# A change to a kernel

A Trainium2 kernel in raw Bass. Each change is traced through the code before it is run; then its result is given, and at the end why.

## The inputs

From the reference program:

~~~python
D_MODEL = 1024
BATCH = 1
SEQ = 512
DEPTH = 1
DEC_BATCH = 1
DEC_SEQ = 32
PAST_LEN = 128
CHUNK = 64
N_HEADS = D_MODEL // 128
HEAD_DIM = 64
V_DIM = 2 * HEAD_DIM
QK_WIDTH = N_HEADS * 2 * HEAD_DIM
V_WIDTH = N_HEADS * V_DIM
ROT_DIM = HEAD_DIM // 4
ROPE_THETA = 500000.0
ATTN_SCALE = HEAD_DIM ** -0.5
Q_BLOCK = 128
POOL_WINDOWS = (2, 4, 8, 16)
N_POOL_GROUPS = 4
POOL_WIDTH = D_MODEL // 2
POOL_GROUP_DIM = POOL_WIDTH // N_POOL_GROUPS
POOL_BUF = max(POOL_WINDOWS) - 1
N_EXPERT_GROUPS = 4
EXPERTS_PER_GROUP = 4
N_EXPERTS = N_EXPERT_GROUPS * EXPERTS_PER_GROUP
EXPERT_TOP_K = 2
EXPERT_HIDDEN = D_MODEL // 2
IN_WIDTH = POOL_WIDTH + 2 * QK_WIDTH + V_WIDTH + 2 * D_MODEL
IN_SPLITS = (POOL_WIDTH, POOL_WIDTH + QK_WIDTH, POOL_WIDTH + 2 * QK_WIDTH, POOL_WIDTH + 2 * QK_WIDTH + V_WIDTH)
RMS_EPS = 1e-6
kernel_name = 'hybrid_pool_diffattn_hiermoe_stream_step'
~~~

The reference program's inputs, by name, type and shape:

~~~text
x_prompt: float32 [1, 512, 1024]
x_sample: float32 [1, 32, 1024]
cache_k: float32 [1, 1, 128, 8, 128]
cache_v: float32 [1, 1, 128, 8, 128]
state_pool: float32 [1, 1, 15, 512]
norm_mix_g: float32 [1, 1024]
w_in: float32 [1, 1024, 5632]
b_gate: float32 [1, 2048]
lambda_q1: float32 [1, 64]
lambda_k1: float32 [1, 64]
lambda_q2: float32 [1, 64]
lambda_k2: float32 [1, 64]
subln_g: float32 [1, 128]
pool_w: float32 [1, 4, 128, 128]
pool_scale: float32 [1, 512]
w_pool_branch: float32 [1, 512, 1024]
w_attn_branch: float32 [1, 1024, 1024]
w_out: float32 [1, 1024, 1024]
norm_ffn_g: float32 [1, 1024]
w_router_group: float32 [1, 1024, 4]
b_router_group: float32 [1, 4]
w_router_expert: float32 [1, 4, 1024, 4]
b_router_expert: float32 [1, 4, 4]
w_expert_gate: float32 [1, 16, 1024, 512]
w_expert_up: float32 [1, 16, 1024, 512]
w_expert_down: float32 [1, 16, 512, 1024]
final_norm_g: float32 [1024]
~~~

## The kernel

This version passes the check below. Parts that the changes do not touch are left out, as marked.

~~~python
import math
from contextlib import ExitStack
import concourse.bass as bass
import numpy as np
from concourse import mybir
F32 = mybir.dt.float32
F32R = mybir.dt.float32r
I32 = mybir.dt.int32
ALU = mybir.AluOpType
ACT = mybir.ActivationFunctionType
AX = mybir.AxisListType
P = 128
D = 1024
# ... lines 14 to 17 left out
NT = 5
LAST = P - DEC
HEADS, HD, CHUNK = 8, 64, 64
ORDER = (0, 1, 2, 4, 3)
# ... lines 22 to 27 left out
EXPERTS, EG, EPG, HID = 16, 4, 4, 512
Q0, GATE0 = POOLW, POOLW + 3 * D
NEG = -1e30
CLAMP, SQ_SCALE, MAP_SCALE = 2.0 ** 100, 2.0 ** -40, 2.0 ** -9
TILES_PER_EXPERT = -(-TOK // P)
ROWS = TILES_PER_EXPERT * EXPERTS
TILE_COLS = TILES_PER_EXPERT + 1
TAIL = 2
# ... lines 36 to 40 left out
RA, S, RM = 4, 4, 24
C_ID, C_COS, C_SIN, C_INV, C_TRI, C_ONE = 0, 128, 288, 448, 508, 636
C_IOTA, C_VAL, C_LIST, C_STEP, C_TILE, C_NONE, C_SLOT, C_W = (
    764, 780, 785, 795, 799, 805, 806, 934)
def constants():
    c = np.zeros((P, C_W), np.float32)
    c[:, C_ID:C_ID + P] = np.eye(P)
    pos = np.arange(NT * P).reshape(NT, P)
    pos[4] = np.concatenate([np.arange(SEQ - LAST, SEQ), PAST + np.arange(DEC)])
# ... lines 50 to 72 left out
def build(nc, a, o):
    base0 = nc.sbuf_base
    base0 = (base0 + 63) // 64 * 64
    K = 1024
    ends = [0]
    def at(name, off, shape, dt=F32):
        n = int(np.prod(shape[1:])) * 4
        ends[0] = max(ends[0], off + n)
        return nc.alloc_sbuf_tensor_at(name, shape, dt, offset=base0 + off)
    def region(off):
        pos = [off]
        def take(name, shape, dt=F32):
# ... lines 85 to 87 left out
        take.pos = pos
        return take
    with ExitStack() as ctx:
        sem = lambda n: ctx.enter_context(nc.semaphore(n))
# ... lines 92 to 95 left out
        cst = small("cst", [P, C_W])
# ... lines 97 to 105 left out
        rsx = small("rsx", [P, NT])
# ... lines 107 to 117 left out
        rb = small("rb", [P, EG + EXPERTS])
# ... lines 119 to 123 left out
        keep = small("keep", [P, NT])
# ... lines 125 to 128 left out
        HR = 58 * K + 64
# ... lines 130 to 169 left out
        slot_hot = at("slot_hot", r3.pos[0], [P, 2, NT, P], F32R)
# ... lines 171 to 176 left out
        oht = r3("oht", [P, 2, NT, EXPERTS])
# ... lines 178 to 187 left out
        gate = at("gate", 170 * K, [P, KD, TOK])
        rawA = at("rawA", 187 * K, [P, RA, SLOT])
        rawM = at("rawM", 99 * K, [P, RM, SLOT])
        r5 = region(195 * K)
        h2T = r5("h2T", [P, KD, P])
        lg = r5("lg", [P, NT, EG + EXPERTS])
        ra = [r5(f"ra{i}", [P, NT, EXPERTS]) for i in range(4)]
        chosen = r5("chosen", [P, 2, NT, EXPERTS])
        pk = r5("pk", [P, 2, NT])
        pj = r5("pj", [P, 2, NT])
        ge = r5("ge", [P, 2, NT, TILE_COLS])
# ... lines 199 to 209 stand in the diff
        sq15 = at("sq15", 167 * K, [P, D])
        gb = at("gb", 203 * K, [P, D])
        rot = at("rot", 203 * K, [P, 4, 160])
        fin = at("fin", 203 * K + 160, [P, NT, HEADS])
        clamped = at("clamped", 96 * K + 256, [P, NT, P])
        ckv = at("ckv", 203 * K + 3584, [P, 2, P])
        stt = at("stt", 116 * K, [16, POOLW])
        pst = at("pst", 203 * K, [P, 2, POOLW])
        assert ends[0] + base0 <= nc.sbuf_usable_end, (ends[0], base0, nc.sbuf_usable_end)
        ps = ctx.enter_context(nc.psum_tensor("ps", [P, 8, 512], F32))
        h2d = nc.dram_tensor("h2_rows", [TOK, D], F32, kind="Internal").ap()
        acc_rows = nc.dram_tensor("sum_rows", [TOK, D], F32, kind="Internal").ap()
        id_in, cst_in, w_small, rows_in = sem("id_in"), sem("cst_in"), sem("w_small"), [sem(f"rows_in{t}") for t in range(NT)]
        raw_in = [sem(f"raw_in{i}") for i in range(RA)]
        raw_h = [sem(f"raw_head{i}") for i in range(RA)]
        hi_done, lo_done, mm_done = sem("hi_done"), sem("lo_done"), sem("mm_done")
        dch, ach = sem("dve_chain"), sem("act_chain")
        ms_done, rt_done, xn_done, xt_mm, xt_hi, xt_lo = (sem(n) for n in (
            "ms_done", "root_done", "xn_done", "xt_mm", "xt_hi", "xt_lo"))
        st_in, st_mm, st_ev, pad_done = sem("state_in"), sem("state_mm"), sem("state_ev"), sem("pad_done")
        last_mm, ws_act, ws_dve, pool_done, dh_done, dl_done = (sem(n) for n in (
            "last_mm", "ws_act", "ws_dve", "pool_done", "pool_hi", "pool_lo"))
        out_done, lam_s, lam_e, lam_done = sem("out_done"), sem("lam_sums"), sem("lam_exp"), sem("lam_done")
        acc_mm, acc_ev, rope_done, vhi_done, vlo_done, ckv_in, kv_out = (sem(n) for n in (
            "acc_mm", "acc_ev", "rope_done", "vhi_done", "vlo_done", "ckv_in", "kv_out"))
        tr_mm, tr_hi, tr_lo, sc_mm, nb_done, exp_done, am_done, ta_mm, ath_done, atl_done, av_mm, av_ev = (
            sem(n) for n in ("tr_mm", "tr_hi", "tr_lo", "sc_mm", "nb_done", "exp_done", "am_done", "ta_mm",
                             "ath_done", "atl_done", "av_mm", "av_ev"))
        sq_done, cl_done, an_done, at_mm, at_hi, at_lo = sem("sq_done"), sem("clamp_done"), sem("an_done"), sem("at_mm"), sem("at_hi"), sem("at_lo")
        ab_sum, ab_hi, ab_lo, o_mm, o_ev = (sem(n) for n in (
            "ab_sum", "ab_hi", "ab_lo", "o_mm", "o_ev"))
        gb_in, h2_done, h2_mm, h2_ev, lg_mm, gd_done, ge_done, sel_done, pos_mm, hot_done, ls_mm, id_done, xg_clear = (
            sem(n) for n in ("gain_in", "h2_done", "h2_mm", "h2_ev", "lg_mm", "gd_done", "ge_done",
                             "sel_done", "pos_mm", "hot_done", "list_mm", "id_done", "xg_clear"))
        eps_done, warm_chain, dec_done = sem("eps_done"), sem("warm_chain"), sem("dec_done")
        cum_done, gb_mm, gb_ev, gate_done = sem("cum_done"), sem("gate_mm"), sem("gate_ev"), sem("gate_done")
        sp_go, pl_mm, pa_half, part_mm = sem("sp_go"), sem("pool_map"), sem("pool_branch_half"), sem("gate_part")
        m_raw = [sem(f"m_raw{i}") for i in range(RM)]
        m_hi, m_lo, m_mm, p_go, xg_mm, xg_hi, xg_lo = (sem(n) for n in (
            "m_hi", "m_lo", "m_mm", "pool_go", "xg_mm", "xg_hi", "xg_lo"))
        si_done, hid_done, hid_mm, hid_hi, hid_lo, y_ev = (sem(n) for n in (
            "silu_done", "hid_done", "hid_mm", "hid_hi", "hid_lo", "y_ev"))
        g_in = [sem(f"gather_in{i}") for i in range(2)]
        y_out = [sem(f"y_out{i}") for i in range(2)]
        Y0 = (3 * 16, 2 * 16)
        EXTRA = (ROWS - EXPERTS) // 2
        LAST_SQUARES = 3 * NT + 4
# ... lines 257 to 262 stand in the diff
        acc_in, wgt_done, lw_mm, lw_done = sem("acc_in"), sem("wgt_done"), sem("lw_mm"), sem("lw_done")
        y15_sum, rs15, y15_done = sem("last_sum"), sem("last_scale"), sem("last_done")
        g_ch, s_ch = sem("gather_copy"), sem("scatter_copy")
        id_m = cst[:, C_ID:C_ID + P]
        col = lambda t: slice(P * t, P * t + P) if t < 4 else slice(TOK - P, TOK)
        w_in = a["w_in"][0]
        def columns(w, c0, rows0, rows=4):
# ... lines 270 to 298 left out
        def keys_at(t):
            return slice(PLACE[t], PLACE[t] + (P * (t + 1) if t < 4 else 2 * P))
        FINAL = (4, 0, 1, 2, 3)
        AT_BANKS = (4, 6, 4, 6, 4)
        TOKEN_PARTS = (slice(0, 2 * P), slice(2 * P, TOK))
        LAST_TILE = ORDER[-1]
        HALVES = (slice(0, HD), slice(HD, P))
# ... lines 306 to 312 stand in the diff
                return 512 if n == jobs[MAP][2][0] else SLOT
            return WH if n < GB0 else SLOT
        def later_source(n):
            if n < AB0:
                m, q = divmod(n - GB0, 2)
                return columns(w_in, GATE0 + D + 256 * m, 4 * q)
            if n < O0:
# ... lines 320 to 344 left out
        def _(sp):
            xp, xs = a["x_prompt"][0], a["x_sample"][0]
            sp.dma_start(x[:, 0, :], xp[0:P]).then_inc(rows_in[0], 16)
            def load(n, src):
                if n >= RA:
                    sp.wait_ge(lo_done, n - RA + 1)
                sp.dma_start(raw_view(n, src), src).then_inc(raw_in[n % RA], 16)
# ... lines 352 to 359 left out
            sp.dma_start(cst[:, P:C_W], a["cst"][:, P:C_W]).then_inc(cst_in, 16)
# ... lines 361 to 366 left out
            sp.dma_start(wr[:, :, 0:EG], a["w_router_group"][0].rearrange("(k p) g -> p k g", p=P)).then_inc(w_small, 16)
# ... lines 368 to 371 left out
            sp.dma_start(rb[:, 0:EG], a["b_router_group"][0].partition_broadcast(P)).then_inc(w_small, 16)
            sp.dma_start(rb[:, EG:20], a["b_router_expert"][0].rearrange("g e -> (g e)").partition_broadcast(P)).then_inc(w_small, 16)
# ... lines 374 to 420 left out
            for n in range(GB0 + 4, O0):
                src = later_source(n)
                load(n, src)
            sp.wait_ge(an_done, 1)
            sp.dma_start(gb[:], a["norm_ffn_g"][0].partition_broadcast(P)).then_inc(gb_in, 16)
# ... lines 426 to 440 left out
            early = [4] + list(range(9, RM - 2))
# ... lines 442 to 458 left out
            sp.wait_ge(h2_done, NT)
            for par in range(2):
                sp.wait_ge(y_out[par], Y0[par])
# ... lines 462 to 464 left out
            sp.dma_start(gb[:], a["final_norm_g"].partition_broadcast(P)).then_inc(gb_in, 16)
# ... lines 466 to 474 left out
            more = sp.value_load(over[0:1, 0:1], min_val=0, max_val=1)
            with sp.If(more > 0):
                with sp.Fori(0, (ROWS - EXPERTS) // 2) as eh:
                    first = sp.snap((2 * eh) % EXPERTS)
# ... lines 479 to 483 left out
            sp.wait_ge(y_out[0], 16 * pairs + Y0[0])
# ... lines 485 to 494 left out
            sp.wait_ge(y_out[1], 16 * pairs + Y0[1] + 16)
        @block.gpsimd
        def _(pool):
# ... lines 498 to 506 left out
            def scatter(i, ip, par, c=None):
# ... lines 508 to 513 left out
                pool.wait_ge(y_out[1 - par], 16 * ip + Y0[1 - par] + 16 * par)
                pool.sem_inc(p_go, 1)
                pool.indirect_dma_start(acc_rows[:, :], bass.IndirectOffsetOnAxis(ap=ydn[:, par:par + 1], axis=0),
                                        yb[:, par, :], None, bounds_check=TOK - 1, oob_is_err=False,
                                        compute_op=ALU.add).then_inc(y_out[par], 16)
            pool.wait_ge(norm_row, 16)
            pool.partition_broadcast(gb[:], gb[0:1, :]).then_inc(gb_in, 16)
            for i, t in enumerate(ORDER):
# ... lines 522 to 527 stand in the diff
                else:
                    pool.dma_start(h2d[SEQ:TOK], hb[LAST:P, i % 2, :]).then_inc(y_out[i % 2], 16)
            pool.wait_ge(xg_clear, 1)
            for par in range(2):
                pool.wait_ge(y_out[par], Y0[par])
            pool.wait_ge(id_done, 1)
            for par in range(2):
# ... lines 535 to 537 left out
            more = pool.value_load(over[0:1, 0:1], min_val=0, max_val=1)
# ... lines 539 to 557 left out
            pool.wait_ge(y_out[0], 16 * ip + Y0[0] + 16)
# ... lines 559 to 571 left out
            pool.indirect_dma_start(o["y_prompt"][0], bass.IndirectOffsetOnAxis(ap=idi[:, ROWS - 1:ROWS], axis=0),
                                    yb[:, 0, :], None, bounds_check=SEQ - 1, oob_is_err=False).then_inc(y_out[1], 16)
            pool.indirect_dma_start(o["y_sample"][0], bass.IndirectOffsetOnAxis(ap=ids[:], axis=0),
                                    yb[:, 0, :], None, bounds_check=DEC - 1, oob_is_err=False).then_inc(y_out[1], 16)
# ... lines 576 to 578 left out
        def _(act):
            def hi(n, w=None):
# ... lines 581 to 595 left out
                nc.scalar.activation(split_slot(n)[0][:, 0:w], rawA[:, n % RA, 0:w], ACT.Copy).then_inc(hi_done, 1)
# ... lines 597 to 601 left out
            def root(rows, t, scratch, done, src=x):
                roots[0] += 1
                nc.scalar.activation(scratch, src[rows, t, :], ACT.Square, accum_out=rsx[rows, t:t + 1]).then_inc(ach, 1)
                act.wait_ge(ach, roots[0])
# ... lines 606 to 613 left out
            act.dma_start(gb[0:1, :], a["norm_mix_g"]).then_inc(norm_row, 16)
            act.dma_start(cst[:, C_ID:C_ID + P], a["cst"][:, C_ID:C_ID + P]).then_inc(id_in, 16)
# ... lines 616 to 620 left out
            def rows_hi(t):
# ... lines 622 to 626 left out
                nc.scalar.activation(hTh[:, :, c0:c0 + n0].rearrange("p (b k) n -> p b k n", b=2), v,
                                     ACT.Copy).then_inc(xt_hi, 1)
# ... lines 629 to 641 left out
            nc.scalar.activation(U[:, :, BUF + SEQ:US], ps[:, 6, :].rearrange("p (g n) -> p g n", g=4)[:, :, 0:BUF],
                                 ACT.Copy).then_inc(st_ev, 1)
# ... lines 644 to 646 left out
            for j, (stage, i, chunks) in enumerate(jobs):
# ... lines 648 to 659 left out
                if stage == "u":
                    early, late = (ps[:, b + 2 * h:b + 2 * h + 2, :] for h in range(2))
# ... lines 662 to 664 left out
                    nc.scalar.activation(U[:, 2 * i:2 * i + 2, US:UW], late[:, :, n1:n1 + DEC], ACT.Copy).then_inc(ws_act, 1)
                elif stage == "gA":
# ... lines 667 to 670 left out
                    if i == 0:
                        act.wait_ge(pool_done, 1)
                        nc.scalar.activation(ddh[:], dd[:], ACT.Copy).then_inc(dh_done, 1)
# ... lines 674 to 704 left out
            def output(g, i):
                for c, t in enumerate(GROUPS[i]):
# ... lines 707 to 709 left out
                    scale = rinv[:, i % 2, c, 0:1]
# ... lines 711 to 713 left out
            def probs_hi(g, i):
                act.wait_ge(ta_mm, NGR * g + i + 1)
                nc.scalar.activation(ath[:], ps[:, 7, :].rearrange("p (k n) -> p k n", k=4), ACT.Copy).then_inc(ath_done, 1)
# ... lines 717 to 728 left out
            def attend(g, nxt, early=None, last=False):
# ... lines 730 to 735 left out
                nc.scalar.activation(vh[:, NT, :], ckv[:, 1, :], ACT.Copy).then_inc(vhi_done, 1)
                act.wait_ge(tr_mm, 2 * g + 1)
                nc.scalar.activation(qh[:, 0:SEQ], ps[:, 5, :], ACT.Copy)
                nc.scalar.activation(kh[:], ps[:, 6, :], ACT.Copy).then_inc(tr_hi, 1)
                act.wait_ge(tr_mm, 2 * g + 2)
                nc.scalar.activation(qh[:, SEQ:TOK], ps[:, 7, LAST:P], ACT.Copy)
                nc.scalar.activation(kth[:], ps[:, 7, P:3 * P], ACT.Copy).then_inc(tr_hi, 1)
                nxt(3)
                nxt(4)
                first = isinstance(g, int) and g == 0
# ... lines 746 to 770 left out
            def gate_block(b):
# ... lines 772 to 775 left out
                nc.scalar.activation(gate[:, b, :].rearrange("p (h n) -> p h n", h=2),
                                     ps[:, 2 * (b % 2):2 * (b % 2) + 2, 0:HALF], ACT.Copy).then_inc(gb_ev, 1)
# ... lines 778 to 781 left out
            def head(h, w_next=WH):
                n = H0 + 4 * h
                first = isinstance(h, int) and h == 1
# ... lines 785 to 790 left out
                attend(h - 1, lambda k: hi_head(k % 4, n + k, h + k // 4, WH if k == 3 else w_next),
                       early=lambda: evacuate(h, (0,)))
# ... lines 793 to 816 left out
            nc.scalar.activation(rsa[:], rsa[:], ACT.Sqrt, scale=1.0 / P).then_inc(rt_done, 1)
            split_to(AB0 + 1)
            def gate_part(b, h):
# ... lines 820 to 824 left out
                nc.scalar.activation(gate[:, b, tc], ps[:, 2 * (b % 2) + h, 0:tc.stop - tc.start], ACT.Copy).then_inc(gb_ev, 1)
            for b in (6, 7):
                gate_part(b, 0)
            for t in range(NT):
# ... lines 829 to 834 left out
                nc.scalar.activation(hTh[:, :, c0:c0 + n0].rearrange("p (b k) n -> p b k n", b=2), v,
                                     ACT.Copy, scale=sbg[:, 0:1]).then_inc(at_hi, 1)
# ... lines 837 to 841 left out
            for m in range(4):
                split_to(AB0 + 2 * m + (4 if m < 3 else 5))
                for b in ((slice(2 * m, 2 * m + 2),) if m < 3 else (slice(6, 7), slice(7, 8))):
                    act.wait_ge(ab_sum, m + 1 if m < 3 else b.stop - 3)
                    nc.scalar.activation(mh[:, b, :], mA[:, b, :], ACT.Copy).then_inc(ab_hi, 1)
            nc.scalar.activation(decm_hi, mA[:, :, SEQ:TOK], ACT.Copy).then_inc(ab_hi, 1)
            split_to(NCH - 1)
            def m_hi_split(n, par, c, rnd, first=False):
                slot = 12 * par + c
                act.wait_ge(m_raw[slot], 16 * (rnd + 1))
                if first:
                    act.wait_ge(o_mm, NT if c < 2 else 2 * NT)
# ... lines 854 to 859 stand in the diff
                act.wait_ge(o_ev, s + 1)
                roots[0] += 1
                nc.scalar.activation(rsq[:, 512 * (s % 2):512 * (s % 2) + 512], x[:, t, hs], ACT.Square, scale=D ** -0.5,
                                     accum_out=ssx[:, t, m:m + 1]).then_inc(ach, 1)
                act.wait_ge(h2_mm, s + 1)
                if s >= 2:
                    act.wait_ge(lg_mm, s - 1)
                elif s == 0:
                    act.wait_ge(lo_done, NCH)
                nc.scalar.activation(h2T[:, 4 * (s % 2):4 * (s % 2) + 4, :],
                                     ps[:, 4 + s % 2, :].rearrange("p (k n) -> p k n", k=4), ACT.Copy).then_inc(h2_ev, 1)
                if m:
                    act.wait_ge(ach, roots[0])
                    act.wait_ge(eps_added, 1)
# ... lines 874 to 880 stand in the diff
            def first_rows_hi():
                for b in range(2):
                    act.wait_ge(xg_mm, b + 1)
                    nc.scalar.activation(xh[:, 4 * b:4 * b + 4, :], ps[:, 2 + b, :].rearrange("p (k n) -> p k n", k=4),
                                         ACT.Copy).then_inc(xg_hi, 1)
            def rows_hi(i, par):
                act.wait_ge(xg_mm, i + 2)
                nc.scalar.activation(xh[:].rearrange("p (b k) n -> p b k n", b=2),
                                     ps[:, 2:4, :].rearrange("p b (k n) -> p b k n", k=4), ACT.Copy).then_inc(xg_hi, 1)
            def item(ip, par, row=None, final=False):
                i = 2 * ip + par
                n0 = 24 * ip + 12 * par
                row = bass.ds(i, 1) if row is None else slice(row, row + 1)
                def ahead(c):
# ... lines 895 to 905 left out
                for half in range(2):
# ... lines 907 to 911 left out
                    nc.scalar.activation(hh[:, 2 * half:2 * half + 2, :],
                                         ps[:, 4, 256 * half:256 * half + 256].rearrange("p (k n) -> p k n", k=2),
                                         ACT.Copy).then_inc(hid_hi, 1)
# ... lines 915 to 921 left out
                act.wait_ge(y_out[par], Y0[par] + 16 * ip)
                act.wait_ge(lw_done, 1)
                for b in range(2):
                    nc.scalar.activation(yb[:, par, 512 * b:512 * b + 512], ps[:, 5 + b, :], ACT.Copy,
                                         scale=lw[:, row]).then_inc(y_ev, 1)
            act.sem_inc(y_ev, 1)
            act.wait_ge(id_done, 1)
            more = act.value_load(over[0:1, 0:1], min_val=0, max_val=1)
# ... lines 930 to 933 left out
            def finish(ip):
# ... lines 935 to 937 left out
                def final_square(j):
# ... lines 939 to 942 left out
                    nc.scalar.activation(fsq[r, j % 2, :], fy[r, t, :], ACT.Square, accum_out=rsx[r, t:t + 1]).then_inc(ach, 1)
                    squared[j] = roots[0]
                def final_root(j):
                    t = FINAL[j]
                    r = every if t < 4 else slice(LAST, P)
                    act.wait_ge(ach, squared[j])
                    nc.scalar.activation(rsx[r, t:t + 1], rsx[r, t:t + 1], ACT.Sqrt, scale=1.0 / D, bias=eps[r]).then_inc(f_rt, 1)
# ... lines 950 to 957 left out
                for b in range(2):
# ... lines 959 to 961 left out
                    nc.scalar.activation(sq15[:, hs], yb[:, 1, hs], ACT.Square, accum_out=sum15[:, b:b + 1]).then_inc(ach, 1)
                last = roots[0]
                act.wait_ge(f_rt, 2)
                final_square(3)
                act.wait_ge(ach, last)
                act.wait_ge(rs15, 1)
                nc.scalar.activation(root15[:], sum15[:, 1:2], ACT.Sqrt, scale=1.0 / D, bias=sum15[:, 0:1]).then_inc(f_rt, 1)
# ... lines 969 to 981 left out
        def _(dve):
            V = nc.vector
            links = [0]
            def link(ins, base=0):
                links[0] += 1
                ins.then_inc(dch, 1)
                dve.wait_ge(dch, base + links[0])
# ... lines 989 to 1150 left out
            def join_sample(g):
                dve.wait_ge(acc_ev, NT * (g + 1))
                V.tensor_tensor(qkv[LAST:P, 4, :], ps[2 * DEC:LAST, 4, 0:384], qkv[LAST:P, 4, :],
                                ALU.add).then_inc(dec_done, 1)
            def rope(g, lk):
# ... lines 1156 to 1166 left out
                V.tensor_tensor(x2, tmp[2], tmp[3], ALU.add).then_inc(rope_done, 1)
# ... lines 1168 to 1192 left out
            def head(h, w_next=WH):
                n = H0 + 4 * h
                first = isinstance(h, int) and h == 1
# ... lines 1196 to 1231 left out
            V.tensor_scalar(rsa[:], rsa[:], P * EPS * SQ_SCALE, None, ALU.add).then_inc(ms_done, 1)
# ... lines 1233 to 1235 left out
            def scaled(t):
# ... lines 1237 to 1255 left out
            for m in range(4):
                b = 4 * (m % 2)
                acc = ps[:, b:b + 4, 0:HALF].rearrange("p (c h) n -> p c h n", c=2)
                four = lambda r: r.rearrange("p c (h n) -> p c h n", h=2)
# ... lines 1260 to 1271 left out
                V.tensor_tensor(mA[:, 2 * m:2 * m + 2, :], mA[:, 2 * m:2 * m + 2, :], gt[:], ALU.add).then_inc(ab_sum, 1)
# ... lines 1273 to 1275 left out
            for c in range(2):
                r = lambda v: v.rearrange("p (h n) -> p h n", h=2)
                link(V.tensor_tensor(r(gt[:, c, :]), ps[:, 4 + 2 * c:6 + 2 * c, 0:HALF], r(gate[:, 6 + c, :]), ALU.mult))
                V.tensor_tensor(mA[:, 6 + c, :], mA[:, 6 + c, :], gt[:, c, :], ALU.add).then_inc(ab_sum, 1)
# ... lines 1280 to 1286 left out
            def add_half(s):
                m, i = divmod(s, NT)
                t, hs = ORDER[i], slice(512 * m, 512 * m + 512)
                dve.wait_ge(o_mm, s + 1)
                if t < 4:
                    V.tensor_tensor(x[:, t, hs], ps[:, s % 4, :], x[:, t, hs], ALU.add).then_inc(o_ev, 1)
                else:
                    link(V.tensor_tensor(x[LAST:P, t, hs], ps[2 * DEC:LAST, s % 4, :], x[LAST:P, t, hs], ALU.add))
                    V.tensor_tensor(x[LAST:P, t, hs], ps[LAST:P, s % 4, :], x[LAST:P, t, hs], ALU.add).then_inc(o_ev, 1)
# ... lines 1296 to 1306 stand in the diff
                                       op0=ALU.mult, op1=ALU.mult).then_inc(h2_done, 1)
            def m_lo_split(c):
# ... lines 1309 to 1315 stand in the diff
                if s == 0:
                    split_to(NCH - 1)
            iota = cst[:, C_IOTA:C_IOTA + EXPERTS].unsqueeze(1).broadcast_to([P, NT, EXPERTS])
            link(V.tensor_tensor(order[:], iota, bc(cst[:, C_VAL:C_VAL + NT], EXPERTS), ALU.mult))
# ... lines 1320 to 1381 stand in the diff
            V.tensor_tensor(rt[:, 8:12, :].rearrange("p g t -> p t g"), gl, bc(gmax, EG), ALU.subtract)
# ... lines 1383 to 1388 stand in the diff
                                      oht[:, k].unsqueeze(2).broadcast_to([P, NT, TILE_COLS - 1, EXPERTS]), ALU.mult)
            ins.then_inc(hot_done, 1)
            dve.wait_ge(ge_done, 1)
            link(V.tensor_reduce(rt[:, 3, :], rt[:, 8:12, :].rearrange("p g t -> p t g"), AX.X, ALU.add))
            link(V.tensor_scalar(rt[:, 4, :], rt[:, 12, :], 1.0, None, ALU.add))
            link(V.tensor_tensor(rt[:, 4, :], rt[:, 4, :], rt[:, 3, :], ALU.mult))
            link(V.reciprocal(rt[:, 4, :], rt[:, 4, :]))
            link(V.tensor_copy(wgt[:, :, 0], rt[:, 4, :]))
# ... lines 1397 to 1403 stand in the diff
                                                 in0=item_hot[:, k].bitcast(F32).rearrange("p t j e -> p t (j e)"),
                                                 in1=w[:, :, k].unsqueeze(2).broadcast_to([P, NT, TILE_COLS * EXPERTS]),
                                                 op0=ALU.is_lt, op1=ALU.mult)
            ins.then_inc(wgt_done, 1)
# ... lines 1408 to 1416 stand in the diff
                dve.wait_ge(id_done, 2)
                link(V.tensor_scalar(ids[:], idi[:, ROWS - 1:ROWS], -float(SEQ), 2.0, ALU.add, ALU.mult))
                V.tensor_scalar(ids[:], ids[:], 1, None, ALU.logical_shift_right).then_inc(ids_done, 1)
            def item(ip, par, final=False):
                i = 2 * ip + par
                n0 = 24 * ip + 12 * par
                def ahead(c):
# ... lines 1424 to 1451 left out
                if final:
                    ahead(11)
# ... lines 1454 to 1456 left out
                ahead(11)
                ahead(12)
                rows(i + 1)
                for c in (13, 14):
                    ahead(c)
            def rows(i):
                dve.wait_ge(xg_hi, i + 2)
# ... lines 1464 to 1470 stand in the diff
                ks = slice(4 * b, 4 * b + 4)
# ... lines 1472 to 1477 stand in the diff
            more = dve.value_load(over[0:1, 0:1], min_val=0, max_val=1)
            with dve.Fori(0, EXPERTS // 2 - 1) as ip:
                for par in range(2):
                    item(ip, par)
            def finish(ip):
                item(ip, 0)
                item(ip, 1, final=True)
                turned = {}
                def turn_root(j, v):
                    dve.wait_ge(f_rt, j)
                    links[0] += 1
                    V.reciprocal(v, v).then_inc(dch, 1)
# ... lines 1490 to 1503 left out
                for b in range(2):
                    hs = slice(512 * b, 512 * b + 512)
                    dve.wait_ge(m_mm, 24 * ip + 24 + b)
                    V.scalar_tensor_tensor(out=yb[:, 1, hs], in0=ps[:, 5 + b, :], scalar=lw[:, ROWS - 1:ROWS], in1=xg[:, 0, hs],
                                           op0=ALU.mult, op1=ALU.add).then_inc(y15_sum, 1)
# ... lines 1509 to 1511 left out
                dve.wait_ge(ach, LAST_SQUARES)
                V.tensor_scalar(sum15[:, 0:1], sum15[:, 0:1], 1.0 / D, EPS, ALU.mult, ALU.add).then_inc(rs15, 1)
# ... lines 1514 to 1533 left out
        def _(pe):
            T = nc.tensor
# ... lines 1536 to 1732 left out
            def values(g, i):
# ... lines 1734 to 1783 left out
            last = HEADS - 1
# ... lines 1785 to 1850 left out
            def turn_half(s):
                m, i = divmod(s, NT)
                t = ORDER[i]
                pe.wait_ge(o_ev, s + 1)
                if s >= 2:
                    pe.wait_ge(h2_ev, s - 1)
                for k in range(4):
                    ins = T.transpose(ps[:, 4 + s % 2, P * k:P * k + P], x[:, t, 512 * m + P * k:512 * m + P * k + P], id_m)
                ins.then_inc(h2_mm, 1)
# ... lines 1860 to 1865 stand in the diff
                ins.then_inc(lg_mm, 1)
            def idle_products(n, bank, one, many):
                for _ in range(n):
                    T.matmul(ps[:, bank, :], one, many, start=True, stop=True)
            chunk = (wh[:, 0, 0:P], wl[:, 0, 0:512])
            slots = (slot_hot[:, 1, 0, :], slot_hot[:, 0, 0:4, :].rearrange("p t n -> p (t n)"))
            for s in range(2 * NT):
                m, i = divmod(s, NT)
                t, bank = ORDER[i], ps[:, s % 4, :]
# ... lines 1875 to 1878 left out
                for q in range(4):
# ... lines 1880 to 1885 left out
                    for j in (2 * q, 2 * q + 1):
                        if s == 0 and q == 3:
                            pe.wait_ge(ab_lo, j - 2)
                        wc = slice(512 * (j % 2), 512 * (j % 2) + 512)
                        if t < 4:
                            ins = three(bank, mh[:, j, col(t)], ml[:, j, col(t)], h[:, wc], l[:, wc], j == 0, j == KD - 1)
                        else:
                            both = decm[:, 2 * DEC * j:2 * DEC * j + P]
                            T.matmul(bank, both, h[:, wc], start=j == 0, stop=False)
                            ins = T.matmul(bank, both, l[:, wc], start=False, stop=j == KD - 1)
                    if q == 1 and s:
                        turn_half(s - 1)
                    if q == 2 and s == 2 * NT - 1:
                        logits_half(s - 1)
# ... lines 1900 to 1930 stand in the diff
                    ins = T.matmul(ps[:, 5, FIRST:ROWS], slot_hot[:, k, t, :],
                                   item_hot[:, k, t].rearrange("p j e -> p (j e)")[:, EXPERTS:TAIL + ROWS],
                                   start=(k == t == 0), stop=(k == 1 and t == NT - 1))
            ins.then_inc(ls_mm, 1)
            idle_products(IDLE[6], 2, *slots)
            def gathered(ip, par, i):
                pe.wait_ge(g_in[par], 16 * (ip + 1))
                if isinstance(i, int) and i == 0:
                    for b in range(2):
                        for k in range(4 * b, 4 * b + 4):
                            ins = T.transpose(ps[:, 2 + b, P * (k % 4):P * (k % 4 + 1)], xg[:, par, P * k:P * k + P], id_m)
# ... lines 1942 to 1996 left out
            more = pe.value_load(over[0:1, 0:1], min_val=0, max_val=1)
# ... lines 1998 to 2039 left out
    for name, shape in _OUTS:
# ... lines 2041 to 2044 left out
~~~

## The check

Each version is built for the chip and then run in the instruction-level simulator with its race detector on. The run must end, and the outputs must be finite and agree with the reference within bounds. A version can fail by a data race, a semaphore race, a deadlock, NaN or inf, wrong values, a read of memory that it has not written, or a refusal by the build. The simulator fills memory that was never written with NaN and refuses most reads of bytes that still belong to an earlier tile. The race detector takes semaphore waits and drains, with what follows from them, as order. Queue order serves between TensorE's matmuls and transposes, except in the row-tile case below; on another engine it does not order a compute instruction's write after an earlier compute instruction's read, whatever the distance. It also counts as data races, when nothing orders them, two engines on one PSUM bank and 32-partition quadrant, reads included; two matmuls from different row tiles of one tiling mode into one bank and quadrant; and two Pool instructions in which different Q7 cores both read or both write the same 16 partitions, the cores being counted from each operand's start partition. A wait on an engine's compute instruction covers its earlier compute instructions. Most reads of SBUF or PSUM bytes last written under another tensor's name are refused, padding included.

## Change 1, to the kernel above

~~~diff
--- before.py
+++ after.py
@@ -199,11 +199,12 @@
         lw = r5("lw", [P, ROWS])
         rt = r5("rt", [P, 16, NT])
         order = r5("order", [P, NT, EXPERTS])
+        picked = r5("picked", [P, NT, EXPERTS])
         assert r5.pos[0] <= 203 * K, r5.pos[0]
         woh = [at(f"woh{i}", o * K, [P, 2, SLOT], F32R) for i, o in enumerate((99, 119))]
         wol = [at(f"wol{i}", o * K, [P, 2, SLOT], F32R) for i, o in enumerate((107, 127))]
         hb = at("hb", 187 * K, [P, 2, D])
-        item_hot = at("item_hot", 195 * K, [P, 2, NT, TILE_COLS, EXPERTS], F32R)
+        item_hot = at("item_hot", HR + 34 * K, [P, 2, NT, TILE_COLS, EXPERTS], F32R)
         fy = at("fy", 99 * K, [P, NT, D])
         ob = at("ob", 139 * K, [P, NT, D])
         fsq = at("fsq", 159 * K, [P, 2, D])
@@ -257,6 +258,8 @@
         ROOTS = (1, 2, 3, 5, 6)
         eps_added = sem("eps_added")
         norm_row = sem("norm_row")
+        scale_done, scaled_done, lg_read = sem("scale_done"), sem("scaled_done"), sem("logits_read")
+        AHEAD = NT - 2
         SUMS_IN = [32] * 4 + [48]
         f_out, f_rt, f_done = (sem(n) for n in ("f_out", "f_root", "f_done"))
         ids_done, f_late = sem("ids_done"), sem("f_late")
@@ -306,7 +309,7 @@
         X_BANKS = (4, 6, 2, 6, 2)
         U_CUT = 2 * P
         U_HALVES = (slice(0, U_CUT), slice(U_CUT, TOK))
-        IDLE = (3, 2, 24, 8, 5, 0, 9)
+        IDLE = (0, 2, 12, 3, 5, 0, 9)
         FIRST = EXPERTS - TAIL
         def words(n):
             if n < H0:
@@ -522,6 +525,9 @@
                 if i == NT - 1:
                     pool.wait_ge(o_mm, 2 * NT)
                     pool.memset(xg[:], 0.0).then_inc(xg_clear, 1)
+                if i >= AHEAD:
+                    pool.wait_ge(scaled_done, i - AHEAD + 1)
+                    pool.tensor_tensor(hb[:, i % 2, :], hb[:, i % 2, :], gb[:], ALU.mult).then_inc(h2_done, 1)
                 pool.wait_ge(h2_done, i + 1)
                 if t < 4:
                     pool.dma_start(h2d[t * P:(t + 1) * P], hb[:, i % 2, :]).then_inc(y_out[i % 2], 16)
@@ -854,6 +860,10 @@
                 else:
                     act.wait_ge(m_mm, n - S + 2)
                 nc.scalar.activation(wh[:, (c + 1) % S, :], rawM[:, slot, :], ACT.Copy).then_inc(m_hi, 1)
+            def scale_rows(i):
+                act.wait_ge(scale_done, i - AHEAD + 1)
+                act.wait_ge(y_out[i % 2], 16 * (i // 2))
+                nc.scalar.activation(hb[:, i % 2, :], x[:, ORDER[i], :], ACT.Copy, scale=rsx[:, i:i + 1]).then_inc(scaled_done, 1)
             for s in range(2 * NT):
                 m, i = divmod(s, NT)
                 t, hs = ORDER[i], slice(512 * m, 512 * m + 512)
@@ -874,7 +884,10 @@
                     nc.scalar.activation(rsx[:, i:i + 1], ssx[:, t, 1:2], ACT.Sqrt, bias=ssx[:, t, 0:1]).then_inc(rt_done, 1)
                 if s in (NT + 1, NT + 2):
                     m_hi_split(s - NT - 1, 0, s - NT - 1, 0, first=True)
+                if s == 2 * NT - 2:
+                    scale_rows(AHEAD)
             m_hi_split(2, 0, 2, 0, first=True)
+            scale_rows(NT - 1)
             act.wait_ge(gd_done, 1)
             nc.scalar.activation(rt[:, 8:13, :], rt[:, 8:13, :], ACT.Exp).then_inc(ge_done, 1)
             warm(ACT.Silu)
@@ -1296,11 +1309,15 @@
             def row_scale(i):
                 dve.wait_ge(o_ev, NT + i + 1)
                 dve.wait_ge(rt_done, NT + 2 + i)
-                link(V.reciprocal(rsx[:, i:i + 1], rsx[:, i:i + 1]))
-            def normal_rows(i, scaled=False):
+                ins = V.reciprocal(rsx[:, i:i + 1], rsx[:, i:i + 1])
+                if i >= AHEAD:
+                    ins.then_inc(scale_done, 1)
+                    dve.wait_ge(scale_done, i - AHEAD + 1)
+                else:
+                    link(ins)
+            def normal_rows(i):
                 t = ORDER[i]
-                if not scaled:
-                    row_scale(i)
+                row_scale(i)
                 if i >= 2:
                     dve.wait_ge(y_out[i % 2], 16 * (i // 2))
                 V.scalar_tensor_tensor(out=hb[:, i % 2, :], in0=x[:, t, :], scalar=rsx[:, i:i + 1], in1=gb[:],
@@ -1309,7 +1326,7 @@
                 dve.wait_ge(m_hi, c + 1)
                 sl = (c + 1) % S
                 V.tensor_tensor(wl[:, sl, :], rawM[:, c, :], wh[:, sl, :].bitcast(F32), ALU.subtract).then_inc(m_lo, 1)
-            bc = lambda r, n: r.unsqueeze(2).broadcast_to([P, NT, n])
+            bc = lambda r, n: r.unsqueeze(2).broadcast_to([P, r.shape[1], n])
             raw = lambda bank: ps[:, bank, 0:NT * 20].rearrange("p (t n) -> p t n", t=NT)
             for s in range(NT):
                 add_half(s)
@@ -1320,62 +1337,87 @@
             dve.wait_ge(ach, 2 * NT)
             V.tensor_scalar(ssx[:, :, 0], ssx[:, :, 0], EPS, None, ALU.add).then_inc(eps_added, 1)
             dve.wait_ge(gb_in, 32)
-            for i in range(NT):
-                if i == NT - 1:
-                    normal_rows(i - 1)
-                    dve.wait_ge(lg_mm, 2 * NT - 1)
-                    early = lg[:, 0:NT - 1, :]
-                    link(V.tensor_tensor(early, raw(7)[:, 0:NT - 1, :], early, ALU.add))
-                    link(V.tensor_tensor(early, early, bc(rsx[:], 20)[:, 0:NT - 1, :], ALU.mult))
-                    V.tensor_tensor(early, early, rb[:].unsqueeze(1).broadcast_to([P, NT - 1, 20]), ALU.add)
-                add_half(NT + i)
-                if i == 0:
-                    dve.wait_ge(lg_mm, NT)
-                    link(V.tensor_copy(lg[:], raw(6)))
-                if 1 <= i < NT - 1:
-                    normal_rows(i - 1)
-                if 2 <= i < 4:
-                    m_lo_split(i - 2)
+            gl, el = lg[:, :, 0:EG], lg[:, :, EG:20]
+            gmax, m1, m2 = rt[:, 0, :], rt[:, 1, :], rt[:, 2, :]
+            def finish_logits(ts):
+                part, n = lg[:, ts, :], ts.stop - ts.start
+                V.tensor_tensor(part, raw(7)[:, ts, :], part, ALU.add).then_inc(lg_read, 1)
+                dve.wait_ge(lg_read, 1 if ts.start == 0 else 2)
+                link(V.tensor_tensor(part, part, bc(rsx[:, ts], 20), ALU.mult))
+                link(V.tensor_tensor(part, part, rb[:].unsqueeze(1).broadcast_to([P, n, 20]), ALU.add))
+            def first_max(ts, src, n, m, out, scratch, op=ALU.is_equal):
+                link(V.tensor_reduce(m[:, ts], src, AX.X, ALU.max))
+                link(V.tensor_tensor(scratch, src, bc(m[:, ts], n), ALU.is_equal))
+                link(V.tensor_tensor(scratch, scratch, order[:, ts, 0:n], ALU.mult))
+                link(V.tensor_reduce(rt[:, 15, ts], scratch, AX.X, ALU.min))
+                link(V.tensor_tensor(out, iota[:, ts, 0:n], bc(rt[:, 15, ts], n), op))
+            def select(ts):
+                n = ts.stop - ts.start
+                others, inside, rest, scratch = (r[:, ts, :] for r in ra)
+                first_max(ts, gl[:, ts, :], EG, gmax, others[:, :, 0:EG], scratch[:, :, 0:EG], ALU.not_equal)
+                four = lambda r: r.rearrange("p t (g e) -> p t g e", g=EG)
+                link(V.tensor_scalar(others[:, :, 0:EG], others[:, :, 0:EG], NEG, None, ALU.mult))
+                link(V.tensor_tensor(four(inside), four(el[:, ts, :]),
+                                     others[:, :, 0:EG].unsqueeze(3).broadcast_to([P, n, EG, EPG]), ALU.add))
+                first_max(ts, inside, EXPERTS, m1, chosen[:, 0, ts, :], scratch)
+                link(V.scalar_tensor_tensor(out=rest, in0=chosen[:, 0, ts, :], scalar=2 * NEG, in1=inside, op0=ALU.mult, op1=ALU.add))
+                first_max(ts, rest, EXPERTS, m2, chosen[:, 1, ts, :], scratch)
+                V.tensor_tensor(picked[:, ts, :], chosen[:, 0, ts, :], chosen[:, 1, ts, :], ALU.add).then_inc(sel_done, 1)
+            kt = lambda r, n: r.unsqueeze(3).broadcast_to([P, 2, r.shape[2], n])
+            row = lambda c, n, m: cst[:, c:c + n].unsqueeze(1).unsqueeze(1).broadcast_to([P, 2, m, n])
+            values = cst[:, C_LIST:C_LIST + 2 * NT].rearrange("p (k t) -> p k t", k=2)
+            positions = (ps[:, 6, 192:192 + AHEAD * EXPERTS].rearrange("p (t e) -> p t e", t=AHEAD),
+                         ps[:, 0, 0:(NT - AHEAD) * EXPERTS].rearrange("p (t e) -> p t e", t=NT - AHEAD))
+            def list_values(ts):
+                v = values[:, :, ts]
+                V.tensor_tensor(oht[:, :, ts, TAIL:], chosen[:, :, ts, :EXPERTS - TAIL], kt(v, EXPERTS - TAIL), ALU.mult)
+                link(V.tensor_tensor(oht[:, :, ts, :TAIL], chosen[:, :, ts, EXPERTS - TAIL:], kt(v, TAIL), ALU.mult))
+            def place(ts, part):
+                n = ts.stop - ts.start
+                dve.wait_ge(pos_mm, part + 1)
+                pos = positions[part].unsqueeze(1).broadcast_to([P, 2, n, EXPERTS])
+                c, k_, j_, g_ = chosen[:, :, ts, :], pk[:, :, ts], pj[:, :, ts], ge[:, :, ts, :]
+                link(V.tensor_tensor(c, c, pos, ALU.mult))
+                link(V.tensor_reduce(k_, c, AX.X, ALU.add))
+                link(V.tensor_tensor(g_[:, :, :, 0:4], kt(k_, 4), row(C_STEP, 4, n), ALU.is_ge))
+                link(V.tensor_reduce(j_, g_[:, :, :, 0:4], AX.X, ALU.add))
+                link(V.scalar_tensor_tensor(out=k_, in0=j_, scalar=float(-P), in1=k_, op0=ALU.mult, op1=ALU.add))
+                link(V.tensor_tensor(g_, kt(j_, TILE_COLS), row(C_TILE, TILE_COLS, n), ALU.is_equal))
+                V.tensor_tensor(item_hot[:, :, ts, 0, :], kt(g_[:, :, :, 0], EXPERTS), oht[:, :, ts, :], ALU.mult)
+                for k in range(2):
+                    ins = V.tensor_tensor(slot_hot[:, k, ts, :], pk[:, k, ts].unsqueeze(2).broadcast_to([P, n, P]),
+                                          cst[:, C_SLOT:C_SLOT + P].unsqueeze(1).broadcast_to([P, n, P]), ALU.is_equal)
+                    ins.then_inc(hot_done, 1)
+            ahead, late = slice(0, AHEAD), slice(AHEAD, NT)
+            add_half(NT)
+            dve.wait_ge(lg_mm, NT)
+            link(V.tensor_copy(lg[:], raw(6)))
+            add_half(NT + 1)
+            normal_rows(0)
+            add_half(NT + 2)
+            normal_rows(1)
+            m_lo_split(0)
+            normal_rows(2)
+            add_half(NT + 3)
+            dve.wait_ge(lg_mm, NT + AHEAD)
+            finish_logits(ahead)
+            select(ahead)
+            row_scale(AHEAD)
+            m_lo_split(1)
+            dve.wait_ge(lg_mm, 2 * NT - 1)
+            finish_logits(slice(AHEAD, NT - 1))
+            add_half(NT + 4)
+            list_values(ahead)
+            dve.wait_ge(ach, 3 * NT)
+            place(ahead, 0)
             row_scale(NT - 1)
             dve.wait_ge(lg_mm, 2 * NT)
             link(V.tensor_tensor(lg[:, NT - 1, :], raw(7)[:, NT - 1, :], lg[:, NT - 1, :], ALU.add))
             link(V.scalar_tensor_tensor(out=lg[:, NT - 1, :], in0=lg[:, NT - 1, :], scalar=rsx[:, NT - 1:NT], in1=rb[:],
                                         op0=ALU.mult, op1=ALU.add))
-            gl, el = lg[:, :, 0:EG], lg[:, :, EG:20]
-            def first_max(src, n, m, onehot, scratch):
-                link(V.tensor_reduce(m, src, AX.X, ALU.max))
-                link(V.tensor_tensor(scratch, src, bc(m, n), ALU.is_equal))
-                link(V.tensor_tensor(scratch, scratch, order[:, :, 0:n], ALU.mult))
-                link(V.tensor_reduce(rt[:, 15, :], scratch, AX.X, ALU.min))
-                link(V.tensor_tensor(onehot, iota[:, :, 0:n], bc(rt[:, 15, :], n), ALU.is_equal))
-            gmax, m1, m2 = rt[:, 0, :], rt[:, 1, :], rt[:, 2, :]
-            first_max(gl, EG, gmax, ra[0][:, :, 0:EG], ra[1][:, :, 0:EG])
-            link(V.tensor_scalar(ra[0][:, :, 0:EG], ra[0][:, :, 0:EG], -NEG, NEG, ALU.mult, ALU.add))
-            link(V.tensor_tensor(ra[1][:].rearrange("p t (g e) -> p t g e", g=EG), el.rearrange("p t (g e) -> p t g e", g=EG),
-                                 ra[0][:, :, 0:EG].unsqueeze(3).broadcast_to([P, NT, EG, EPG]), ALU.add))
-            first_max(ra[1][:], EXPERTS, m1, chosen[:, 0], ra[3][:])
-            link(V.scalar_tensor_tensor(out=ra[2][:], in0=chosen[:, 0], scalar=2 * NEG, in1=ra[1][:], op0=ALU.mult, op1=ALU.add))
-            first_max(ra[2][:], EXPERTS, m2, chosen[:, 1], ra[3][:])
-            V.tensor_tensor(ra[1][:], chosen[:, 0], chosen[:, 1], ALU.add).then_inc(sel_done, 1)
-            kt = lambda r, n: r.unsqueeze(3).broadcast_to([P, 2, NT, n])
-            row = lambda c, n: cst[:, c:c + n].unsqueeze(1).unsqueeze(1).broadcast_to([P, 2, NT, n])
-            values = cst[:, C_LIST:C_LIST + 2 * NT].rearrange("p (k t) -> p k t", k=2)
-            V.tensor_tensor(oht[:, :, :, TAIL:], chosen[:, :, :, :EXPERTS - TAIL], kt(values, EXPERTS - TAIL), ALU.mult)
-            link(V.tensor_tensor(oht[:, :, :, :TAIL], chosen[:, :, :, EXPERTS - TAIL:], kt(values, TAIL), ALU.mult))
-            normal_rows(NT - 1, scaled=True)
-            dve.wait_ge(pos_mm, 1)
-            pos = ps[:, 7, 0:NT * EXPERTS].rearrange("p (t e) -> p t e", t=NT).unsqueeze(1).broadcast_to([P, 2, NT, EXPERTS])
-            link(V.tensor_tensor(chosen[:], chosen[:], pos, ALU.mult))
-            link(V.tensor_reduce(pk[:], chosen[:], AX.X, ALU.add))
-            link(V.tensor_tensor(ge[:, :, :, 0:4], kt(pk[:], 4), row(C_STEP, 4), ALU.is_ge))
-            link(V.tensor_reduce(pj[:], ge[:, :, :, 0:4], AX.X, ALU.add))
-            link(V.scalar_tensor_tensor(out=pk[:], in0=pj[:], scalar=float(-P), in1=pk[:], op0=ALU.mult, op1=ALU.add))
-            link(V.tensor_tensor(ge[:], kt(pj[:], TILE_COLS), row(C_TILE, TILE_COLS), ALU.is_equal))
-            V.tensor_tensor(item_hot[:, :, :, 0, :], kt(ge[:, :, :, 0], EXPERTS), oht[:], ALU.mult)
-            for k in range(2):
-                ins = V.tensor_tensor(slot_hot[:, k], pk[:, k].unsqueeze(2).broadcast_to([P, NT, P]),
-                                      cst[:, C_SLOT:C_SLOT + P].unsqueeze(1).broadcast_to([P, NT, P]), ALU.is_equal)
-                ins.then_inc(hot_done, 1)
+            select(late)
+            list_values(late)
+            place(late, 1)
             dve.wait_ge(cum_done, 1)
             link(V.tensor_reduce(rt[:, 7, 0:1], ps[:, 6, 128:128 + EXPERTS], AX.X, ALU.max))
             V.tensor_scalar(over[:], rt[:, 7, 0:1], float(P), None, ALU.is_gt)
@@ -1383,6 +1425,10 @@
             V.tensor_tensor(rt[:, 12, :], m2, m1, ALU.subtract).then_inc(gd_done, 1)
             dve.wait_ge(ls_mm, 1)
             V.tensor_scalar(idi[:, 0:FIRST], ps[:, 5, 0:FIRST], float(NO_ROW), None, ALU.add).then_inc(id_done, 1)
+            for part, ts in enumerate((ahead, late)):
+                ins = V.scalar_tensor_tensor(out=keep[:, ts], in0=positions[part][:, :, EXPERTS - 1], scalar=float(P),
+                                             in1=picked[:, ts, EXPERTS - 1], op0=ALU.is_lt, op1=ALU.mult)
+            link(ins)
             for k in range(2):
                 ins = V.tensor_tensor(item_hot[:, k, :, 1:, :],
                                       ge[:, k, :, 1:].unsqueeze(3).broadcast_to([P, NT, TILE_COLS - 1, EXPERTS]),
@@ -1397,7 +1443,7 @@
             link(V.tensor_tensor(wgt[:, :, 1], rt[:, 4, :], rt[:, 12, :], ALU.mult))
             link(V.tensor_copy(wgh[:], wgt[:]))
             link(V.tensor_tensor(wgl[:], wgt[:], wgh[:].bitcast(F32), ALU.subtract))
-            dve.wait_ge(hot_done, 3)
+            dve.wait_ge(hot_done, 5)
             for part, w in ((0, wgh[:].bitcast(F32)), (1, wgl[:])):
                 for k in range(2):
                     ins = V.scalar_tensor_tensor(out=item_w[:, part, k], scalar=-0.5,
@@ -1408,9 +1454,6 @@
             dve.wait_ge(ls_mm, 2)
             V.tensor_scalar(idi[:, FIRST:ROWS], ps[:, 5, FIRST:ROWS], float(NO_ROW), None, ALU.add).then_inc(id_done, 1)
             def tail_lists():
-                place = ps[:, 7, 0:NT * EXPERTS].rearrange("p (t e) -> p t e", t=NT)[:, :, EXPERTS - 1]
-                link(V.scalar_tensor_tensor(out=keep[:], in0=place, scalar=float(P), in1=ra[1][:, :, EXPERTS - 1],
-                                            op0=ALU.is_lt, op1=ALU.mult))
                 link(V.scalar_tensor_tensor(out=keep[:], in0=keep[:], scalar=float(4 * NO_ROW),
                                             in1=cst[:, C_LIST:C_LIST + NT], op0=ALU.mult, op1=ALU.add))
                 V.tensor_scalar(kept[:], keep[:], float(NO_ROW), None, ALU.add)
@@ -1464,7 +1507,6 @@
                 V.tensor_tensor(xl[:].rearrange("p (b k) n -> p b k n", b=2),
                                 ps[:, 2:4, :].rearrange("p b (k n) -> p b k n", k=4),
                                 xh[:].bitcast(F32).rearrange("p (b k) n -> p b k n", b=2), ALU.subtract).then_inc(xg_lo, 2)
-            tail_lists()
             dve.sem_inc(hid_done, 1)
             for b in range(2):
                 dve.wait_ge(xg_hi, b + 1)
@@ -1472,6 +1514,7 @@
                 V.tensor_tensor(xl[:, ks, :], ps[:, 2 + b, :].rearrange("p (k n) -> p k n", k=4), xh[:, ks, :].bitcast(F32),
                                 ALU.subtract).then_inc(xg_lo, 1)
             m_lo_split(2)
+            tail_lists()
             dve.wait_ge(lw_mm, 1)
             link(V.tensor_copy(lw[:], ps[:, 4, ROWS:2 * ROWS]))
             V.tensor_tensor(lw[:], ps[:, 4, 2 * ROWS:3 * ROWS], lw[:], ALU.add).then_inc(lw_done, 1)
@@ -1860,6 +1903,8 @@
             def logits_half(s):
                 m, i = divmod(s, NT)
                 pe.wait_ge(h2_ev, s + 1)
+                if s >= 2 * NT - 2:
+                    pe.wait_ge(lg_read, s - 2 * NT + 3)
                 for k in range(4):
                     ins = T.matmul(ps[:, 6 + m, 20 * i:20 * i + 20], h2T[:, 4 * (s % 2) + k, :], wr[:, 4 * m + k, :],
                                    start=k == 0, stop=k == 3)
@@ -1900,31 +1945,42 @@
                 ins.then_inc(o_mm, 1)
                 if 0 < s < 2 * NT - 1:
                     logits_half(s - 1)
+            ones, tri = cst[:, C_ONE:C_ONE + P], cst[:, C_TRI:C_TRI + P]
+            flat = picked[:].rearrange("p t e -> p (t e)")
+            position = ps[:, 6, 192:192 + AHEAD * EXPERTS]
+            position_late = ps[:, 0, 0:(NT - AHEAD) * EXPERTS]
+            es = lambda first, last: slice(first * EXPERTS, last * EXPERTS)
+            more = dict(skip_group_check=True)
+            pe.wait_ge(sel_done, 1)
+            T.matmul(position, tri, flat[:, es(0, AHEAD)], start=True, stop=False, **more)
+            for d in range(1, AHEAD):
+                ins = T.matmul(position[:, es(d, AHEAD)], ones, flat[:, es(0, AHEAD - d)], start=False, stop=d == AHEAD - 1, **more)
+            ins.then_inc(pos_mm, 1)
             idle_products(IDLE[0], 2, *chunk)
             turn_half(2 * NT - 1)
             idle_products(IDLE[1], 2, *chunk)
             logits_half(2 * NT - 1)
+            for first, last, to in ((1, 3, 0), (2, 3, 0), (0, 2, 0), (0, 1, 1)):
+                T.matmul(position_late[:, es(to, to + last - first)], ones, flat[:, es(first, last)], start=first == 1, stop=False, **more)
+            def lists(ts, part):
+                for k in range(2):
+                    pe.wait_ge(hot_done, 2 * part + k + 1)
+                    for t in range(NT)[ts]:
+                        ins = T.matmul(ps[:, 5, 0:FIRST], slot_hot[:, k, t, :], item_hot[:, k, t, 0, TAIL:],
+                                       start=(part == k == t == 0), stop=(k == 1 and t == NT - 1))
+                return ins
+            lists(slice(0, AHEAD), 0)
             idle_products(IDLE[2], 2, *chunk)
-            pe.wait_ge(sel_done, 1)
-            ones, tri = cst[:, C_ONE:C_ONE + P], cst[:, C_TRI:C_TRI + P]
-            picked = ra[1][:].rearrange("p t e -> p (t e)")
-            T.matmul(ps[:, 7, 0:NT * EXPERTS], tri, picked, start=True, stop=False, skip_group_check=True)
-            for d in range(1, NT):
-                ins = T.matmul(ps[:, 7, d * EXPERTS:NT * EXPERTS], ones, picked[:, 0:(NT - d) * EXPERTS], start=False,
-                               stop=d == NT - 1, skip_group_check=True)
-            ins.then_inc(pos_mm, 1)
+            pe.wait_ge(sel_done, 2)
+            T.matmul(position_late, tri, flat[:, es(AHEAD, NT)], start=False, stop=False, **more)
+            T.matmul(position_late[:, es(1, 2)], ones, flat[:, es(AHEAD, NT - 1)], start=False, stop=True, **more).then_inc(pos_mm, 1)
             for t in range(NT):
-                ins = T.matmul(ps[:, 6, 128:128 + EXPERTS], ones, ra[1][:, t, :], start=t == 0, stop=t == NT - 1)
+                ins = T.matmul(ps[:, 6, 128:128 + EXPERTS], ones, flat[:, EXPERTS * t:EXPERTS * t + EXPERTS], start=t == 0, stop=t == NT - 1)
             ins.then_inc(cum_done, 1)
             idle_products(IDLE[3], 2, *chunk)
-            for k in range(2):
-                pe.wait_ge(hot_done, k + 1)
-                for t in range(NT):
-                    ins = T.matmul(ps[:, 5, 0:FIRST], slot_hot[:, k, t, :], item_hot[:, k, t, 0, TAIL:],
-                                   start=(k == t == 0), stop=(k == 1 and t == NT - 1))
-            ins.then_inc(ls_mm, 1)
+            lists(slice(AHEAD, NT), 1).then_inc(ls_mm, 1)
             idle_products(IDLE[4], 2, *slots)
-            pe.wait_ge(hot_done, 3)
+            pe.wait_ge(hot_done, 5)
             pe.wait_ge(id_done, 1)
             for k in range(2):
                 for t in range(NT):
~~~

### Trace

1. The hunks, in order.
- `picked` [P,5,16] added to r5. `item_hot` moves from 195K to HR+34K.
- New semaphores `scale_done`, `scaled_done`, `lg_read`; AHEAD = 3. IDLE counts change.
- Pool: for i = 3, 4, multiplies `hb` by `gb` and increments `h2_done`.
- ACT: `scale_rows` writes `hb` from `x` with scale `rsx`.
- DVE: `row_scale` signals `scale_done` for i ≥ 3; `bc` is generalised.
- DVE: routing is split into tiles 0:3 and 3:5, with positions in bank 6 columns 192:240 and bank 0 columns 0:32.
- `keep` is computed earlier, the `hot_done` wait goes 3 → 5, `tail_lists` moves.
- PE: `lg_read` waits in `logits_half`, split position matmuls, `lists` in two parts into bank 5.

2. Space. r5 per partition: h2T 4096, lg 400, ra 1280, chosen 640, pk 40, pj 40, ge 2·5·6·4 = 240 (TOK = 544, TILE_COLS = 6), lw 320, rt 320, order 320, picked 320. The sum is 8016 ≤ 8192, so the assert holds unless `take` pads; its body is left out. `item_hot` is 3840 bytes from 92K+64 = 94272 to 98112. `clamped` starts at 96K+256 = 98560, so those two are disjoint. The other tenants of that range are in lines left out.

3. Counts. DVE increments `h2_done` for i = 0, 1, 2 and Pool for i = 3, 4: total 5, matching SP's `wait_ge(h2_done, NT)`. Pool's increment at i = 3 follows its own wait `h2_done ≥ 3` at i = 2, so each value has one source. `lg_read` reaches 2, `sel_done` 2, `pos_mm` 2, `hot_done` 2+2+1 = 5. All waits match.

4. Is there a cycle around `lg_read`? PE order: main(s), `o_mm`, `logits_half(s-1)`; inside s = 9, `turn_half(8)` at q = 1 and `logits_half(8)` at q = 2.
- `logits_half(7)` gives `lg_mm` = 8 after main(8) and needs `h2_ev ≥ 8`, from `turn_half(7)`, which needs `add_half(7)`. DVE issues that before `wait_ge(lg_mm, 8)`.
- `logits_half(8)` waits `lg_read ≥ 1` and `h2_ev ≥ 9`; `add_half(8)` and `finish_logits(ahead)` both come earlier on DVE.
- DVE waits `lg_mm ≥ 9`, met by `logits_half(8)`, then `add_half(9)` waits `o_mm ≥ 10`. ACT's `scale_rows(3)` at s = 8 waits `scale_done ≥ 1` from `row_scale(3)`, which waits `rt_done ≥ 10`, the Sqrt of s = 8 issued just before.
- `place(ahead)` needs `pos_mm ≥ 1`, which needs only `sel_done ≥ 1`. `wait_ge(ach, 15)` is ACT's Square at s = 9, which needs `add_half(9)`, already issued.
- ACT's `m_hi_split(2)` waits `o_mm ≥ 10`, then `scale_rows(4)` waits `row_scale(4)`, which needs the s = 9 Sqrt, earlier on ACT.
No cycle forms.

5. `finish_logits(3:4)` multiplies by `rsx[:, 3:4]`; `row_scale(3)` precedes it with a self-wait on `scale_done`. ACT reads `rsx[:,3]` after `scale_done ≥ 1`, and in the routing DVE only reads it afterwards.

6. Bank 7. DVE reads it in `finish_logits(ahead)` after `lg_mm ≥ 8`; the next PE write, `logits_half(8)`, waits `lg_read ≥ 1`. The second read follows `lg_mm ≥ 9`, and `logits_half(9)` waits `lg_read ≥ 2`. Closed by those two waits.

7. `hb`. `scale_rows(3)` writes slot 1 after `y_out[1] ≥ 16`, the store of i = 1; `scale_rows(4)` writes slot 0 after `y_out[0] ≥ 32`. Pool multiplies after `scaled_done`, in place over partitions 0 to 127 with SBUF operands, and waits `h2_done ≥ i+1` before its DMA. Its `gb` read is ordered through `scale_done`, which follows DVE's `wait_ge(gb_in, 32)`. SP's reload of `gb` waits `h2_done ≥ 5`. At i = 4 the memset of `xg` precedes the new multiply; the cores write their own partitions in both, so the same core meets the same 16 partitions.

8. Bank 0. main(8) writes bank 8 % 4 = 0 and `add_half(8)` reads it. The late position matmuls follow `turn_half(9)`, whose wait `o_ev ≥ 10` covers that read. Accumulation: (1,3)→0 starts, giving slot 3 = t1, slot 4 = t2; then slot 3 += t2; slots += t0, t1; slot 4 += t0; later tri and t3. Both prefixes are complete. DVE reads after `pos_mm ≥ 2`. Its later read in `keep` comes before the DVE work that feeds the expert products.

9. Bank 5. `turn_half(9)` writes bank 4 + 1 = 5, and ACT reads it into `h2T`. `lists(ahead)` follows `logits_half(9)`, whose wait `h2_ev ≥ 10` covers that read. The group stays open across matmuls into banks 2, 0 and 6 only.

10. Bank 6, first part. The position write follows `sel_done ≥ 1`, which covers DVE's copy `raw(6)`. DVE reads columns 192:240 in `place(ahead)` after `pos_mm ≥ 1`. The count matmuls into columns 128:144 follow `sel_done ≥ 2`, issued after `place(ahead)`. Their `start=True` clears written-bits over the bank; the Trainium skill's page "PSUM — Partial Sum Buffer" states that this clears bits and leaves the data readable, so columns 192:240 still hold the positions. DVE reads the counts after `cum_done`.

11. Bank 6, the moved read. `keep[:, ahead]` reads `positions[0][:, :, 15]` in bank 6 after `wait_ge(ls_mm, 1)`, so all earlier PE writes are complete. Does PE touch bank 6 or 0 while it runs? After `ls_mm` PE does idle products into bank 2, then waits `hot_done ≥ 5`, an increment issued after `link(ins)` on `keep`. Later PE writes are therefore ordered after it. The printed ACT work at that time is the Exp on `rt` in SBUF. Closed by `pe.wait_ge(hot_done, 5)`.

12. Same-engine neighbours on DVE. `picked` is written unlinked, then read by `keep` after many links. `select(ahead)` ends unlinked, and `row_scale(3)` self-waits next. In `list_values(late)` the link covers the `picked` write's reads of `chosen` before `place` overwrites it. `item_hot[..., 0, :]` is unlinked but PE's wait on `hot_done` covers it. `select(late)` uses other t slices of `ra`, `chosen` and `rt[:, 15]`. The `not_equal` times NEG gives NEG outside the chosen group and zero inside, as before.

13. Name hazards. `item_hot` no longer lies over `h2T`, which is still live at `place(ahead)`. `slot_hot` is now written before `turn_half(9)` and `logits_half(9)` finish. Its address and its co-tenants are left out. At that point DVE has `o_mm ≥ 10` through `add_half(9)`, covering PE's reads of `mh`, `ml`, `decm` and the weights, and `ach ≥ 15`, covering ACT's writes of `rsq`. `list_values(ahead)` writes `oht` before the `ach` wait; whether `oht` overlaps `rsq` cannot be seen. `link` counts are unaffected at `dch`, being generated from `links`; the `base` use is left out.

14. Weighing. No printed line shows a race, cycle or wrong count. The riskiest new accesses are the early writes of `slot_hot`, `oht` and the relocated `item_hot`, closed as far as visible by `dve.wait_ge(o_mm, s + 1)` in `add_half(9)` and `dve.wait_ge(ach, 3 * NT)`; the remainder rests on addresses left out. Next is bank 7, closed by `pe.wait_ge(lg_read, s - 2 * NT + 3)`. The forecast is a pass, with a data race through unseen aliasing as the main risk.

Verdict before the run: it passes the check (chance of passing: 62 in 100).

### Result

The version passed the check. It also gave the right result on a Trainium2 chip.

## Why change 1 passed

A near version produced NaN or inf:

~~~text
output 0 (1, 512, 1024): relative error nan (under 2e-2 is asked for); farthest at (0, 134, 0): nan for 1.375082015991211; 20480 of 524288 elements are not finite
output 1 (1, 32, 1024): relative error 1.379e-01 (under 2e-2 is asked for); farthest at (0, 24, 858): -0.44657599925994873 for 0.33644166588783264
output 2 (1, 1, 512, 8, 128): relative error 2.336e-06 (under 2e-2 is asked for); farthest at (0, 0, 85, 6, 39): -3.9270169734954834 for -3.927043914794922
output 3 (1, 1, 512, 8, 128): relative error 2.333e-06 (under 2e-2 is asked for); farthest at (0, 0, 256, 7, 89): -4.575344085693359 for -4.575372695922852
[cut]
~~~

From that version to this one:

~~~diff
--- before.py
+++ after.py
@@ -310,5 +310,5 @@
         U_CUT = 2 * P
         U_HALVES = (slice(0, U_CUT), slice(U_CUT, TOK))
-        IDLE = (0, 2, 12, 3, 5, 0, 9, 1)
+        IDLE = (0, 2, 12, 3, 5, 0, 9)
         FIRST = EXPERTS - TAIL
         def words(n):
@@ -1368,5 +1368,5 @@
             values = cst[:, C_LIST:C_LIST + 2 * NT].rearrange("p (k t) -> p k t", k=2)
             positions = (ps[:, 6, 192:192 + AHEAD * EXPERTS].rearrange("p (t e) -> p t e", t=AHEAD),
-                         ps[:, 7, 128:128 + (NT - AHEAD) * EXPERTS].rearrange("p (t e) -> p t e", t=NT - AHEAD))
+                         ps[:, 0, 0:(NT - AHEAD) * EXPERTS].rearrange("p (t e) -> p t e", t=NT - AHEAD))
             def list_values(ts):
                 v = values[:, :, ts]
@@ -1949,5 +1949,5 @@
             flat = picked[:].rearrange("p t e -> p (t e)")
             position = ps[:, 6, 192:192 + AHEAD * EXPERTS]
-            position_late = ps[:, 7, 128:128 + (NT - AHEAD) * EXPERTS]
+            position_late = ps[:, 0, 0:(NT - AHEAD) * EXPERTS]
             es = lambda first, last: slice(first * EXPERTS, last * EXPERTS)
             more = dict(skip_group_check=True)
@@ -1959,9 +1959,8 @@
             idle_products(IDLE[0], 2, *chunk)
             turn_half(2 * NT - 1)
+            idle_products(IDLE[1], 2, *chunk)
+            logits_half(2 * NT - 1)
             for first, last, to in ((1, 3, 0), (2, 3, 0), (0, 2, 0), (0, 1, 1)):
                 T.matmul(position_late[:, es(to, to + last - first)], ones, flat[:, es(first, last)], start=first == 1, stop=False, **more)
-            idle_products(IDLE[1], 2, *chunk)
-            logits_half(2 * NT - 1)
-            idle_products(IDLE[7], 2, *chunk)
             def lists(ts, part):
                 for k in range(2):
~~~

The fragile place is where the late position group sits and when it opens. In the near version `position_late` was `ps[:, 7, 128:128 + (NT - AHEAD) * EXPERTS]`, and its four partial matmuls (`start=first == 1`) ran before `logits_half(2 * NT - 1)`. For s = 9 that call writes `ps[:, 6 + m, 20 * i:20 * i + 20]`, bank 7 columns 80:100, with `start=k == 0`.

The rule comes from the Trainium skill's page "PSUM — Partial Sum Buffer": a starting matmul clears the written-bits of the whole bank on the quadrants it writes, and a later non-starting matmul overwrites where the bit is clear. So `T.matmul(position_late, tri, ..., start=False)` replaced the counts from tiles 0:3 instead of adding to them.

Late tokens then got positions that collide with earlier tokens' slots, and `lists` summed two values into one row id. Rows dropped or misdirected that way likely explain the message: 20480 / 1024 is 20 rows' worth of non-finite elements in output 0, wrong values in output 1, outputs 2 and 3 clean. The message does not name the path.

The passing version uses `ps[:, 0, 0:(NT - AHEAD) * EXPERTS]`. While that group is open, the other printed matmuls go to banks 5 and 2. Placing the group after `logits_half` also puts its start after the last printed start in bank 7. Either edit alone: not run.

The trace in hindsight. Step 8 decided it: it recounted the bank 0 prefixes and closed the earlier read with `o_ev ≥ 10`. It did not list the matmuls issued while that group is open, the check the near version fails; step 9 made that check for bank 5, and step 10 weighed a later start's clearing in bank 6, after the group there had closed. Steps 2 and 13 rested on left-out lines: `take`, the `base` use of `link`, and the addresses near `item_hot`, `slot_hot` and `oht`. Step 8's remark on reuse of bank 0 by the expert products also did. The run settles that neither the build nor the race detector objected there, and the chip result was right.

To carry over. When a PSUM accumulation is split into an early and a late part, list every matmul and transpose issued between its first and last instruction, and check that no transpose and no matmul with `start=True` writes the same bank and quadrants, even at other columns.
